# A change to a kernel

A Trainium2 kernel in raw Bass. Each change is traced through the code before it is run; then its result is given, and at the end why.

## The inputs

From the reference program:

~~~python
D_MODEL = 1024
BATCH = 1
SEQ = 256
DEPTH = 1
POOL_WINDOWS = (2, 4, 8, 16)
POOL_GROUPS = len(POOL_WINDOWS)
POOL_GROUP_W = 128
POOL_W = POOL_GROUPS * POOL_GROUP_W
GDN_HEADS = 8
GDN_DK = 128
GDN_DV = 128
GDN_W = GDN_HEADS * GDN_DK
GDN_CONV = 4
GDN_CHUNK = 64
N_BRANCH = 2
IN_SPLITS = (POOL_W,
             POOL_W + 3 * GDN_W,
             POOL_W + 4 * GDN_W,
             POOL_W + 4 * GDN_W + GDN_HEADS,
             POOL_W + 4 * GDN_W + 2 * GDN_HEADS)
IN_W = POOL_W + 4 * GDN_W + 2 * GDN_HEADS + N_BRANCH * D_MODEL
N_EXPERTS = 32
TOP_K = 4
EXPERT_HIDDEN = D_MODEL
SWIGLU_LIMIT = 7.0
SWIGLU_ALPHA = 1.702
MOE_BLOCK = 128
RMS_EPS = 1e-6
ADA_INIT_SCALE = 0.5
kernel_name = "hybrid_pool_gdn_moe_adaln"
_drawn_inputs = setup_inputs
def setup_inputs(seed: int = 0) -> dict:
    key = jax.random.key(seed)
    ks = jax.random.split(key, 26)
    L, D = DEPTH, D_MODEL
    nrm = lambda k, shape: jax.random.normal(k, shape, jnp.float32)
    fan = lambda k, shape, fan_in: nrm(k, shape) * fan_in ** -0.5
    dt = jnp.exp(jax.random.uniform(ks[11], (L, GDN_HEADS), jnp.float32,
                                    minval=math.log(1e-3), maxval=math.log(1e-1)))
    return {
        "x": nrm(ks[0], (BATCH, SEQ, D)),
        "c": nrm(ks[1], (BATCH, D)),
        "ada_w": fan(ks[2], (L, D, 6 * D), D) * ADA_INIT_SCALE,
        "ada_b": 0.01 * nrm(ks[3], (L, 6 * D)),
        "norm_mix_g": 1.0 + 0.05 * nrm(ks[4], (L, D)),
        "norm_ffn_g": 1.0 + 0.05 * nrm(ks[5], (L, D)),
        "w_in": fan(ks[6], (L, D, IN_W), D),
        "conv_w": fan(ks[7], (L, GDN_CONV, 3 * GDN_W), GDN_CONV),
        "pool_w": fan(ks[8], (L, POOL_GROUPS, POOL_GROUP_W, POOL_GROUP_W), POOL_GROUP_W),
        "pool_scale": 1.0 + 0.05 * nrm(ks[9], (L, POOL_W)),
        "a_log": jnp.log(jax.random.uniform(ks[10], (L, GDN_HEADS), jnp.float32, minval=1.0, maxval=16.0)),
        "dt_bias": dt + jnp.log(-jnp.expm1(-dt)),
        "gdn_norm_g": 1.0 + 0.05 * nrm(ks[12], (L, GDN_DV)),
        "w_pool_out": fan(ks[13], (L, POOL_W, D), POOL_W),
        "w_gdn_out": fan(ks[14], (L, GDN_W, D), GDN_W),
        "w_out": fan(ks[15], (L, D, D), D),
        "router_w": fan(ks[16], (L, D, N_EXPERTS), D),
        "router_b": 0.01 * nrm(ks[17], (L, N_EXPERTS)),
        "exp_w1": fan(ks[18], (L, N_EXPERTS, D, 2 * EXPERT_HIDDEN), D),
        "exp_b1": 0.01 * nrm(ks[19], (L, N_EXPERTS, 2 * EXPERT_HIDDEN)),
        "exp_w2": fan(ks[20], (L, N_EXPERTS, EXPERT_HIDDEN, D), EXPERT_HIDDEN),
        "exp_b2": 0.01 * nrm(ks[21], (L, N_EXPERTS, D)),
        "final_norm_g": 1.0 + 0.05 * nrm(ks[22], (D,)),
    }
def setup_inputs(seed=0):
    import zlib
    import numpy as np
    out = dict(_drawn_inputs(seed))
    spreads = {}
    factors = {'ada_b': 3.364,
     'norm_mix_g': 3.447,
     'pool_scale': 5.152,
     'a_log': 3.572,
     'gdn_norm_g': 7.455,
     'router_b': 49.232,
     'exp_b1': 64.0,
     'exp_b2': 64.0,
     'norm_ffn_g': 8.0}
    for name, (base, spread) in spreads.items():
        noise = np.random.default_rng([zlib.crc32(name.encode()), seed]).standard_normal(out[name].shape)
        drawn = base * np.exp(spread * noise) if base else spread * noise
        out[name] = __import__('jax').numpy.asarray(drawn.astype(out[name].dtype))
    for name, factor in factors.items():
        out[name] = (out[name] * factor).astype(out[name].dtype)
    return out
~~~

## The kernel

This version passes the check below. Parts that the changes do not touch are left out, as marked.

~~~python
from contextlib import ExitStack
import numpy as np
import concourse.bass as bass
from concourse import mybir
F32 = mybir.dt.float32
I32 = mybir.dt.int32
U32 = mybir.dt.uint32
ALU = mybir.AluOpType
ACT = mybir.ActivationFunctionType
AX = mybir.AxisListType
P = 128
D = 1024
S = 256
T = S // P
KC = D // P
HEADS = 8
HG = 4
HALF = P // 2
POOL_BANK = (2, 0, 1, 3)
LEVELS = (8, 16, 32, 64)
OCT = 8
# ... lines 22 to 25 left out
E = 32
TOPK = 4
SLOTS = 64
MAX_BLOCKS = E + TOPK * S // SLOTS
# ... lines 30 to 42 left out
ROW_G2 = 64
ROW_POOL = 72
ROW_GDN = 76
ROWS = 77
# ... lines 47 to 54 stand in the diff
CONST_W = _at
def constants():
    c = np.zeros((P, CONST_W), np.float32)
    r, q = np.meshgrid(np.arange(P), np.arange(P), indexing="ij")
    near = (r // HALF == q // HALF) & (r <= q)
    def put(name, a):
        o, w = CONST[name]
        c[:, o:o + w] = a
    put("ident", r == q)
    put("ones", 1.0)
    put("firsts", r[:, :1] % 32 == 0)
    put("causal", r <= q)
    put("near", near)
# ... lines 68 to 77 stand in the diff
    put("expert", (r[:, :E] % SLOTS == e) & (r[:, :E] % SLOTS < E))
    put("row", np.arange(P)[:, None])
    put("sixteen", r[:, :16] % 32 == q[:, :16])
    put("pick", np.arange(63) == 31)
    put("qscale", np.where(np.arange(P) % 32 < HEADS // 4, P, 1)[:, None])
    t = np.arange(16)
    put("count", np.concatenate([1.0 / np.minimum(t + 1, w) for w in WINDOWS]))
    return c
def program(nc, x, c, ada_w, ada_b, norm_mix_g, norm_ffn_g, w_in, conv_w, pool_w, pool_scale, a_log,
            dt_bias, gdn_norm_g, w_pool_out, w_gdn_out, w_out, router_w, router_b, exp_w1, exp_b1,
            exp_w2, exp_b2, final_norm_g, const, out):
    with ExitStack() as ctx:
# ... lines 90 to 92 left out
        def sem(name):
            return ctx.enter_context(nc.semaphore(name))
# ... lines 95 to 98 left out
        qkv = sb("qkv", [P, 24, S])
        region_y = sb("region_y", [P, KC, S])
        region_z = sb("region_z", [P, HEADS, S])
        work = sb("work", [P, 9728])
# ... lines 103 to 116 left out
        def const_tile(name):
            o, w = CONST[name]
            return consts[:, o:o + w]
        ident = const_tile("ident")
        ones = const_tile("ones")
        def over_heads(tile):
            return tile.unsqueeze(1).to_broadcast([P, HG, P])
        def per_head(a):
            return a.unsqueeze(2).to_broadcast([P, HG, P])
# ... lines 126 to 129 left out
        sq = work[:, 0:4096].rearrange("p (i n) -> p i n", i=8)
        norms = work[:, 0:S]
        u_pool = work[:, 4096:5120].rearrange("p (g s) -> p g s", g=4)
        pool_a = work[:, 5120:6144].rearrange("p (g s) -> p g s", g=4)
        pool_b = work[:, 6144:7168].rearrange("p (g s) -> p g s", g=4)
        y_pool = work[:, 7168:8192].rearrange("p (g s) -> p g s", g=4)
        pw = work[:, 8192:8704].rearrange("p (g n) -> p g n", g=4)
        wba = work[:, 8704:8960].rearrange("p (c n) -> p c n", c=KC)
        rows = work[:, 8832:8960]
        conv_rows = work[:, 8960:9088]
        ba_strips = work[:, 8960:9216]
        ada_row = [qkv[:, i:i + 2, :].rearrange("p a s -> p (a s)") for i in (20, 22)]
        ada_sum = region_z[:, :, :].rearrange("p (b a h) s -> p b a (h s)", b=2, a=2)
        def matrices(tensor, i):
# ... lines 144 to 150 stand in the diff
        oct_inv = oct_tiles[:, 64:128].rearrange("p (t h j) -> p t h j", t=T, h=HG)
        oct_all = oct_tiles[:, 64:128].rearrange("p (b j) -> p b j", j=OCT)
        oct_step = oct_tiles[:, 128:192].rearrange("p (b j) -> p b j", j=OCT)
        state = work[:, 9216:9728].rearrange("p (h n) -> p h n", h=HG)
# ... lines 155 to 157 left out
        o_sq = work[:, 0:2048].rearrange("p (b n) -> p b n", b=4)
# ... lines 159 to 163 left out
        gt1_row = work[:, 5120:6144]
        h2 = v_of.rearrange("p h s -> p (h s)").rearrange("p (t d) -> p t d", t=T)
        m = 0
        def take(n, parts=P):
            nonlocal m
            a = work[0:parts, m:m + n]
# ... lines 170 to 202 left out
        each4 = b8[:, 1280:1536].rearrange("p (t r e) -> p t r e", t=T, r=TOPK)
        expw = b8[:, 452:468].rearrange("p (t n) -> p t n", t=T)
        bank = [ctx.enter_context(nc.psum_tensor(f"bank{i}", [P, 512], F32)) for i in range(8)]
        def pair(i):
# ... lines 207 to 212 stand in the diff
        rows_in = sem("rows_in")
        c_in = sem("c_in")
        tables_in = sem("tables_in")
        x_in = sem("x_in")
# ... lines 217 to 255 left out
        act_norm = sem("act_norm")
# ... lines 257 to 266 left out
        act_decay = sem("act_decay")
        pool_decay = sem("pool_decay")
        vec_l = sem("vec_l")
        vec_kq = sem("vec_kq")
        pe_nat = sem("pe_nat")
# ... lines 272 to 277 stand in the diff
        pe_oct = sem("pe_oct")
        pe_invT = sem("pe_invT")
        act_invT = sem("act_invT")
        pe_prod = sem("pe_prod")
# ... lines 282 to 354 left out
        def cut(w, lo, n=CW):
            return w[0, :, lo:lo + n].rearrange("(c p) n -> p c n", p=P)
# ... lines 357 to 359 left out
        for half in range(2):
            ada = [("ada", cut(ada_w, CW * (half + 2 * i))) for i in range(2)]
            chunks += ada if half else ada + [("qkv", cut(w_in, COL_QKV + CW * i)) for i in range(2)]
# ... lines 363 to 374 left out
        for n, (kind, _) in enumerate(chunks):
# ... lines 376 to 396 left out
        def start_of(eng, n):
            return eng.value_load(blocks_i[0:1, bass.ds(n + P, 1)], min_val=0, max_val=S - SLOTS)
        @block.sync
        def _(sp):
# ... lines 401 to 404 left out
            for n, (kind, src) in enumerate(chunks):
# ... lines 406 to 430 left out
            for i in range(2):
                at = slice(i * SLOTS, i * SLOTS + E)
                sp.dma_start(b1_rows[at, :], exp_b1[0][:, i * D:(i + 1) * D]).then_inc(b_in, 16)
                sp.dma_start(b2_rows[at, :], exp_b2[0][:, i * 512:(i + 1) * 512]).then_inc(b_in, 16)
# ... lines 435 to 439 left out
            for i in range(2 * T):
                cut_ = slice((i % 2) * 512, (i % 2 + 1) * 512)
# ... lines 442 to 445 left out
        def _(pool):
# ... lines 447 to 454 left out
            for i in range(8):
                pool.wait_ge(act_silu, i + 1)
                src = qkv[:, 2 * i:2 * i + 2, :].rearrange("p a s -> p (a s)")
                nc.gpsimd.tensor_tensor(sq[:, i, :], src, src, ALU.mult).then_inc(pool_sq, 1)
# ... lines 459 to 478 stand in the diff
                nc.gpsimd.tensor_tensor(o_sq[:, b, :], o_flat[:, b, :], o_flat[:, b, :], ALU.mult).then_inc(pool_osq, 1)
            pool.wait_ge(act_spread, 4)
            pool.wait_ge(vec_h2, 1)
            nc.gpsimd.tensor_tensor(h2[:, 0, :], h2[:, 0, :], shift_row, ALU.add).then_inc(pool_h2, 1)
        @block.scalar
        def _(act):
# ... lines 485 to 489 left out
            for row, src, n in ((ROW_G1, norm_mix_g, 8), (ROW_G2, norm_ffn_g, 8), (ROW_POOL, pool_scale, 4),
                                (ROW_GDN, gdn_norm_g, 1)):
                act.dma_start(rows[row:row + n, :], src.rearrange("l (r n) -> (l r) n", n=P)).then_inc(rows_in, 16)
# ... lines 493 to 502 left out
            for i, n in enumerate(chunk_no["ada"]):
                act.wait_ge(used[n], 1)
                at_least(act, pe_adacol, i // 2)
                nc.scalar.activation(ada_row[i % 2], bank[5][:, :], ACT.Copy).then_inc(act_adarow, 1)
            for i in range(12):
                if i == 11:
                    act.wait_ge(pe_bastrips, 1)
                    nc.scalar.activation(ba_strips, bank[5][:, 0:S], ACT.Copy).then_inc(act_bastrips, 1)
# ... lines 511 to 526 left out
            nc.scalar.activation(norms, bank[4][:, 0:S], ACT.Sqrt, scale=const_tile("qscale"),
                                 bias=small[:, 17:18]).then_inc(act_norm, 1)
# ... lines 529 to 536 left out
            for g in range(2):
                for t in range(T):
                    act.wait_ge(vec_darg, 4 * g + t + 1)
                    nc.scalar.activation(decay[:, t], decay[:, t], ACT.Exp, scale=-1.0).then_inc(act_decay, 1)
# ... lines 541 to 544 left out
                def gt1_copy(i):
                    act.wait_ge(pe_spread, i + 2)
                    nc.scalar.activation(gt1_row[:, i * 512:(i + 1) * 512], bank[6][:, :],
                                         ACT.Copy).then_inc(act_gt1, 1)
                if g:
                    gt1_copy(0)
                act.wait_ge(act_ba, 3)
# ... lines 552 to 558 stand in the diff
                    act.wait_ge(pe_nat, 2 * g + 2 - t)
                    for out_, b, what in ((kbg if t else kdec, 3 * t + 1, BEG if t else KDF), (vb, 3 * t + 2, BETA)):
                        for h in range(HG):
                            ins = nc.scalar.activation(out_[:, t, h], quad(b)[:, h], ACT.Copy,
                                                       scale=heads_in[:, what, t, HG * g + h:HG * g + h + 1])
                    ins.then_inc(act_nat2, 1)
                if g:
# ... lines 566 to 580 stand in the diff
                    nc.scalar.activation(vb[:, t], quad(3 * t), ACT.Copy).then_inc(act_u, 1)
                z_copy(2 * g + 1)
                if g:
                    gate1_copy(0)
                act.wait_ge(pe_qs, g + 1)
                for h in range(HG):
                    ins = nc.scalar.activation(o_nat[:, g, 1, h], quad(3)[:, h], ACT.Copy,
                                               scale=heads_in[:, EG, 1, HG * g + h:HG * g + h + 1])
                ins.then_inc(act_qs, 1)
# ... lines 590 to 599 left out
            for i, row in enumerate((scale_row, shift_row)):
                act.wait_ge(pe_spread, i + 4)
                for h in range(2):
                    at = slice(h * SLOTS, (h + 1) * SLOTS)
                    nc.scalar.activation(row.rearrange("q (c p) -> q p c", c=KC)[:, at, :],
                                         bank[4 + 2 * i + h][:, :].rearrange("q (p c) -> q p c", c=KC),
                                         ACT.Copy).then_inc(act_spread, 1)
# ... lines 607 to 610 left out
            def copy_x1T(n):
                act.wait_ge(pe_x1T, n + 1)
                nc.scalar.activation(x1T[:, 4 * (n % 2):4 * (n % 2) + 4, (n // 2) * P:(n // 2 + 1) * P],
                                     bank[n][:, :].rearrange("p (f s) -> p f s", f=4), ACT.Copy).then_inc(act_x1T, 1)
# ... lines 615 to 629 left out
            nc.scalar.activation(gt2_row, bank[6][:, :], ACT.Copy).then_inc(act_gt2, 1)
            act.wait_ge(vec_logits, 2)
            nc.scalar.activation(expw[:, :, 0:4], expw[:, :, 0:4], ACT.Exp).then_inc(act_top, 1)
            def gathered(m):
                act.wait_ge(pe_gather, m + 1)
                at_least(act, pe_xturn, m)
                nc.scalar.activation(x_nat, bank[3][:, :], ACT.Copy).then_inc(act_xnat, 1)
            def turned_x(m):
                act.wait_ge(pe_xturn, m + 1)
                nc.scalar.activation(xT.rearrange("p c a s -> p (c a s)"), bank[3][:, :], ACT.Copy).then_inc(act_xT, 1)
            def turned_act(n, b):
                act.wait_ge(pe_actT, 2 * n + b + 1)
                nc.scalar.activation(actT[:, b].rearrange("p c a s -> p (c a s)"), bank[b][:, 0:256],
                                     ACT.Copy).then_inc(act_actT, 1)
            def serve(n, last=False):
# ... lines 645 to 651 left out
                nc.scalar.activation(wselT, bank[2][:, 0:T * P], ACT.Copy).then_inc(act_selT, 1)
# ... lines 653 to 674 left out
        def _(pe):
# ... lines 676 to 710 left out
            nc.tensor.transpose(bank[7][:, 0:8], rows[ROW_C:ROW_C + 8, :], ident[0:8, 0:8]).then_inc(pe_c, 1)
# ... lines 712 to 726 left out
            nc.tensor.transpose(bank[0][:, 128:128 + 96], conv_rows[0:96, :], ident[0:96, 0:96]).then_inc(pe_rows, 1)
# ... lines 728 to 855 left out
            for r in range(4):
                if r:
                    pe.wait_ge(vec_norm, 4 * r)
                for j in range(4):
                    at = slice(32 * j, 32 * j + 32)
                    mm = nc.tensor.matmul(bank[4 + j][:, 0:S],
                                          ident[at, 32 * j + r:32 * j + r + 1].to_broadcast([32, P]), norms[at, :],
# ... lines 863 to 870 left out
            def z_tile(i, a, lo=0, hi=KC):
                n = chunk_no["z"][i // 2]
                j = 2 * (i % 2) + a
                if a == 0 and lo == 0:
                    arrived(n)
                    pe.wait_ge(*((act_z, i) if i else (vec_mod2, 1)))
                for k in range(lo, hi):
                    mm = nc.tensor.matmul(pair(7)[:, a, :], w_slot(n, j, k), hT[:, k, :],
                                          start=(k == 0), stop=(k == KC - 1))
                if a and hi == KC:
# ... lines 881 to 897 left out
            def spread(cols_, half, b):
                for j in range(4):
                    f = 4 * half + j
                    mm = nc.tensor.matmul(bank[b][:, j * P:(j + 1) * P], cols_[:, f:f + 1].to_broadcast([P, P]), ident,
                                          start=True, stop=True)
                return mm
            for g in range(2):
                hs = [HG * g + h for h in range(HG)]
                lo, hi = slice(0, HALF), slice(HALF, P)
                for t in range(T):
                    b = 2 * g + t
                    tok = slice(t * P, (t + 1) * P)
# ... lines 910 to 922 left out
                    def grow(t):
                        pe.wait_ge(vec_diag, 2 * g + t + 1)
                        nc.tensor.matmul(quad(3 * t)[:, :, hi], ones[hi, :], prod[hi, t, :, hi], start=True, stop=True)
                        nc.tensor.matmul(quad(3 * t)[lo, :, lo], ones[lo, lo], prod[lo, t, :, lo],
                                         start=True, stop=True)
                        nc.tensor.matmul(quad(3 * t)[hi, :, lo], ones[lo, lo], prod[lo, t, :, hi],
# ... lines 929 to 943 left out
                else:
                    for k in range(KC):
                        mm = nc.tensor.matmul(bank[6][:, 0:E], mod[:, 24 + k:25 + k].to_broadcast([P, P]), rw[:, k, :],
                                              start=(k == 0), stop=(k == KC - 1))
                    mm.then_inc(pe_spread, 1)
                def turn_l(t):
                    for h in range(HG):
                        mm = nc.tensor.transpose(quad(3)[:, h], decay[:, t, h], ident)
                    mm.then_inc(pe_lT, 1)
                pe.wait_ge(vec_oct, g + 1)
                nc.tensor.matmul(bank[0][:, :], const_tile("octs"), prod[:, 0].rearrange("p h n -> p (h n)"),
                                 start=True, stop=True).then_inc(pe_oct, 1)
                pe.wait_ge(vec_darg, 4 * g + 4)
                turn_l(1)
# ... lines 958 to 964 stand in the diff
                    for h in hs:
                        mm = nc.tensor.transpose(quad(3 * t + 2)[:, h % HG], v_of[:, h, t * P:(t + 1) * P], ident)
                    mm.then_inc(pe_nat, 1)
                z_tile(2 * g + 1, 0)
                if g:
                    gt1_half(1)
                for t in range(T):
# ... lines 972 to 990 stand in the diff
                        pe.wait_ge(act_prod, 8 * g + 2 * i + t + 1)
# ... lines 992 to 1008 stand in the diff
                    for h in range(HG):
                        mm = nc.tensor.matmul(quad(3 * t)[:, h], invT[:, t, h], vb[:, t, h], start=True, stop=True)
                    if t:
                        for h in range(HG):
                            mm = nc.tensor.matmul(quad(3 * t + 1)[:, h], kbg[:, t, h], invT[:, t, h],
# ... lines 1014 to 1016 left out
                for h in range(HG):
                    mm = nc.tensor.matmul(quad(2)[:, h], kdec[:, 0, h], vb[:, 0, h], start=True, stop=True)
                mm.then_inc(pe_o, 1)
                for h in range(HG):
                    mm = nc.tensor.matmul(quad(1)[:, h], decayT[:, 0, h], vb[:, 0, h], start=True, stop=True)
# ... lines 1022 to 1026 left out
                for h in range(HG):
                    mm = nc.tensor.matmul(quad(5)[:, h], kbg[:, 1, h], state[:, h], start=True, stop=True)
# ... lines 1029 to 1037 left out
                for h in range(HG):
                    mm = nc.tensor.matmul(quad(4)[:, h], decayT[:, 1, h], vb[:, 1, h], start=True, stop=True)
# ... lines 1040 to 1052 left out
            for h in range(HEADS):
                for t in range(T):
                    mm = nc.tensor.transpose(pair(h // 2)[:, h % 2, t * P:(t + 1) * P],
                                             o_nat[:, h // HG, t, h % HG], ident)
# ... lines 1057 to 1068 left out
            def mix_out(n, lo=0, hi=KC):
                t, h = n // 2, n % 2
                for k in range(lo, hi):
# ... lines 1072 to 1076 left out
                if hi == KC:
                    mm.then_inc(pe_mo, 1)
            def turn_x1(n):
                t, h = n // 2, n % 2
                pe.wait_ge(vec_x1, n + 1)
                for j in range(4):
                    f = 4 * h + j
                    mm = nc.tensor.transpose(bank[n][:, j * P:(j + 1) * P], xt[:, t, f * P:(f + 1) * P], ident)
# ... lines 1085 to 1125 left out
                mm = nc.tensor.matmul(bank[5][:, t * E:(t + 1) * E], const_tile("before"), mask[:, t, :],
                                      start=True, stop=(t == 0))
# ... lines 1128 to 1188 left out
            def w2_chunk(n, b, e, last=False):
                pe.wait_ge(act_actT, 2 * n + b + 1)
                pe.wait_ge(landed[4 + b], 16 * (e + USES + 1))
                for h in range(2):
                    if last and b and h:
                        pe.wait_ge(last_in, 16)
                    for c in range(2):
                        for o in range(2):
                            lo = c * D + o * 512
# ... lines 1198 to 1201 left out
            def combine(n, last=False):
                pe.wait_ge(vec_y, n + 1)
                pe.wait_ge(act_selT, n + 1)
                for t in range(T):
                    for h in range(2):
                        at = slice(h * SLOTS, (h + 1) * SLOTS)
# ... lines 1208 to 1211 left out
            def biases_out():
                pe.wait_ge(vec_route, 1)
                pe.wait_ge(vec_b2, 2)
                for t in range(T):
                    for h in range(2):
                        at = slice(h * SLOTS, h * SLOTS + E)
# ... lines 1218 to 1286 left out
        def _(dve):
            chain = [0]
            def link(*steps):
                for ins in steps:
                    chain[0] += 1
                    ins.then_inc(vec_chain, 1)
                dve.wait_ge(vec_chain, chain[0])
            tt, ts, stt = nc.vector.tensor_tensor, nc.vector.tensor_scalar, nc.vector.scalar_tensor_tensor
# ... lines 1295 to 1298 left out
            for t in range(T):
                ts(xt[:, t, :], xt[:, t, :], stat[:, 0, 2 + t:3 + t], None, ALU.mult).then_inc(vec_xn, 1)
# ... lines 1301 to 1304 left out
            def ada_sums(n, place):
# ... lines 1306 to 1309 left out
                for k in range(KC):
                    half = ada_sum[:, n % 2, k % 2, :]
                    if k > 1:
                        dve.wait_ge(vec_adastep, KC * n + k - 1)
                        ins = stt(half, w[:, k, :], c_act[:, k:k + 1], half, ALU.mult, ALU.add)
                    else:
                        ins = ts(half, w[:, k, :], c_act[:, k:k + 1], None, ALU.mult)
                    ins.then_inc(vec_adastep, 1)
# ... lines 1318 to 1320 left out
            for half in range(2):
                at = slice(4 * half, 4 * half + 4)
                dve.wait_ge(pe_adacol, half + 1)
# ... lines 1324 to 1328 left out
                dve.wait_ge(pe_xT, half + 1)
                for f in range(4 * half, 4 * half + 4):
                    ins = ts(hT[:, f, :], turned(f), scale1[:, f:f + 1], mod[:, f:f + 1], ALU.mult, ALU.add)
                    ins.then_inc(vec_hT, 1)
            for i in range(12):
                dve.wait_ge(pe_pair, i + 1)
                src = pair(i % 4)
                for j in range(TAPS - 1, -1, -1):
                    shift = TAPS - 1 - j
                    steps = []
                    for a in range(2):
# ... lines 1340 to 1343 left out
                        else:
                            steps.append(stt(qkv[:, f, shift:S], src[:, a, 0:S - shift], w, qkv[:, f, shift:S],
# ... lines 1346 to 1356 left out
            tt(heads_in[:, APLUS], bank[4][:, 0:32].rearrange("p (t n) -> p t n", t=T)[:, :, 8:16],
               small[:, 0:8].unsqueeze(1).to_broadcast([P, T, HEADS]), ALU.add).then_inc(vec_ba, 1)
# ... lines 1359 to 1365 left out
            for i in range(4):
                dst, w = held[i % 2], 2 ** i
                link(tt(dst[:, i:4, w:S], src[:, i:4, w:S], src[:, i:4, 0:S - w], ALU.add),
                     copy(dst[:, i:4, 0:w], src[:, i:4, 0:w]))
                src = dst
            counts = const_tile("count").rearrange("p (g n) -> p g n", g=4)
            dve.wait_ge(tables_in, 16)
            ts(small[:, 17:18], const_tile("qscale"), EPS, None, ALU.mult)
            for i, w in enumerate(WINDOWS):
                src = held[i % 2]
                link(tt(pool_b[:, i, 0:16], src[:, i, 0:16], counts[:, i, :], ALU.mult),
                     stt(pool_b[:, i, 16:S], src[:, i, 16:S], 1.0 / w, u_pool[:, i, 16:S], ALU.mult, ALU.subtract))
            tt(pool_b[:, :, 0:16], pool_b[:, :, 0:16], u_pool[:, :, 0:16], ALU.subtract).then_inc(vec_pooled, 1)
            dve.wait_ge(act_ba, 2)
            u, denom, z, z2, acc = (heads_in[:, what] for what in (EMAG, ONEP, LN1P, MAG, KDF))
            link(ts(denom, u, 2.0, None, ALU.add))
            link(recip(denom, denom), ts(heads_in[:, APLUS], heads_in[:, APLUS], 0.0, None, ALU.max))
            link(tt(z, u, denom, ALU.mult))
            link(tt(z2, z, z, ALU.mult))
            link(ts(acc, z2, 1.0 / 17, None, ALU.mult))
# ... lines 1386 to 1389 left out
            stt(heads_in[:, G], heads_in[:, LN1P], -1.0, small[:, 24:32].unsqueeze(1).to_broadcast([P, T, HEADS]),
# ... lines 1391 to 1394 left out
            for i in range(4):
                ins = ts(y_pool[:, i, :], pair(4 + i // 2)[:, i % 2, :], cols[:, ROW_POOL + i:ROW_POOL + i + 1], None,
                         ALU.mult)
            ins.then_inc(vec_ypool, 1)
# ... lines 1399 to 1401 left out
            dve.wait_ge(act_norm, 1)
# ... lines 1403 to 1408 left out
            for r in range(4):
                dve.wait_ge(pe_norm, r + 1)
                for j in range(4):
                    a = qkv[:, 4 * r + j, :]
                    tt(a, a, bank[4 + j][:, 0:S], ALU.mult).then_inc(vec_norm, 1)
# ... lines 1414 to 1429 left out
            for g in range(2):
                def head(what, t, h):
                    return heads_in[:, what, t, HG * g + h:HG * g + h + 1]
                lo, hi = slice(0, HALF), slice(HALF, P)
                def heads(what, t):
                    return per_head(heads_in[:, what, t, HG * g:HG * g + HG])
                for t in range(T):
                    for part, at, what in ((lo, lo, GC), (lo, hi, GCX), (hi, hi, GC)):
                        ins = tt(prod[part, t, :, at], ident[part, part].unsqueeze(1).to_broadcast([HALF, HG, HALF]),
                                 heads_in[part, what, t, HG * g:HG * g + HG].unsqueeze(2)
# ... lines 1440 to 1446 stand in the diff
                        ins = ts(decay[:, t, h], quad(3 * t)[:, h], head(GC, t, h), 0.0, ALU.subtract, ALU.max)
                    ins.then_inc(vec_darg, 1)
                for t in range(T):
                    dve.wait_ge(act_decay, 4 * g + t + 1)
                    dve.wait_ge(pe_kk, 2 * g + t + 1)
                    for h in range(HG):
                        ins = stt(decay[:, t, h], quad(3 * t + 1)[:, h], head(BETA, t, h), decay[:, t, h],
                                  ALU.mult, ALU.mult)
                    ins.then_inc(vec_l, 1)
                copy(oct_all, lane.unsqueeze(1).to_broadcast([P, 2 * HG, OCT]))
                for t in range(T):
                    for h in range(HG):
                        ts(decayT[:, t, h, lo], quad(3 * t)[:, h, lo], head(GC, t, h), 0.0, ALU.subtract, ALU.min)
# ... lines 1460 to 1468 stand in the diff
                   lane.unsqueeze(1).unsqueeze(3).to_broadcast([P, 2 * HG, OCT, OCT]), ALU.mult).then_inc(vec_oct, 1)
                dve.wait_ge(vec_oct, g + 1)
                for t in range(T):
# ... lines 1472 to 1474 left out
                rows_of = bank[0][:, :].rearrange("p (b i j) -> p b i j", i=OCT, j=OCT)
                for k in range(OCT - 1, 0, -1):
                    link(tt(oct_step[:, :, 0:k], oct_all[:, :, k:k + 1].to_broadcast([P, 2 * HG, k]),
                            rows_of[:, :, k, 0:k], ALU.mult))
# ... lines 1479 to 1486 stand in the diff
                    for k in range(KC):
                        ins = ts(rw[:, k, :], rw[:, k, :], scale2[:, k:k + 1], None, ALU.mult)
                    ins.then_inc(vec_rbias, 1)
                for i, s in enumerate(LEVELS):
                    for t in range(T):
# ... lines 1492 to 1504 stand in the diff
                dve.wait_ge(pe_o, 3 * g + 1)
                copy(state, quad(2)).then_inc(vec_state, 1)
                dve.wait_ge(pe_o, 3 * g + 2)
# ... lines 1508 to 1510 left out
                tt(vb[:, 1], vb[:, 1], quad(5), ALU.subtract).then_inc(vec_vnew, 1)
# ... lines 1512 to 1540 left out
            def half_of_sum(t):
                dve.wait_ge(act_x1sq, 2 * t + 1)
                ts(small[:, 18 + t:19 + t], stat[:, 1, 2 * t:2 * t + 1], 1.0 / D, EPS, ALU.mult, ALU.add)\
# ... lines 1544 to 1551 left out
            lanes = const_tile("iota")[:, 0:E]
            def choose(t):
# ... lines 1554 to 1558 left out
                link(tt(each4[:, t], lanes.unsqueeze(1).to_broadcast([P, TOPK, E]),
                        idx[:, t, 0:TOPK].unsqueeze(2).to_broadcast([P, TOPK, E]), ALU.is_equal))
                nc.vector.tensor_reduce(mask[:, t, :], each4[:, t].rearrange("p r e -> p e r"), AX.X, ALU.add)\
                    .then_inc(vec_mask, 1)
                ts(expw[:, t, 0:4], top[:, t, 0:4], top[:, t, 0:1], None, ALU.subtract).then_inc(vec_logits, 1)
# ... lines 1564 to 1578 left out
            slots = const_tile("iota")[:, 1:S + 1]
            def select(e, start):
                for t in range(T):
                    ins = ts(sel[:, t, :], slots[:, bass.ds(start, SLOTS)],
                             slot_of[:, t, bass.ds(e, 1)], None, ALU.is_equal)
                ins.then_inc(vec_sel, 1)
            def mark(e):
                ts(onehot, ones[:, 0:SLOTS], const_tile("expert")[:, bass.ds(e, 1)], None, ALU.mult)\
# ... lines 1587 to 1593 left out
            link(ts(counts_e[:, 0:1], bank[6][0:E, 0:1], float(SLOTS), 1.0, ALU.is_gt, ALU.add))
            for k in range(2, -(-S // SLOTS)):
                link(ts(counts_e[:, 1:2], bank[6][0:E, 0:1], float(SLOTS * k), None, ALU.is_gt))
                link(tt(counts_e[:, 0:1], counts_e[:, 0:1], counts_e[:, 1:2], ALU.add))
            ts(blocks_row, ones[0:E, :], counts_e[:, 0:1], None, ALU.mult).then_inc(vec_blocks, 1)
            dve.wait_ge(pe_route, 3)
            row = const_tile("row")
# ... lines 1601 to 1626 left out
            for h in range(2):
                at = slice(h * SLOTS, h * SLOTS + E)
                ins = tt(b2_rows[at, :], b2_rows[at, :], gt2_row[at, :], ALU.mult)
            ins.then_inc(vec_b2, 1)
            dve.wait_ge(pe_route, 5)
            copy(gatewT, bank[2][:, 0:S]).then_inc(vec_b2, 1)
            def gated(n, b):
                at_least(dve, vec_act, 2 * n + b - 1)
                src = bank[b][:, :].rearrange("p (i a) -> p a i", a=2)
                ts(glu[:, b, :], src[:, 0, :], LIMIT, None, ALU.min).then_inc(vec_glu, 1)
                ts(lin[:, b, :], src[:, 1, :], LIMIT, -LIMIT, ALU.min, ALU.max).then_inc(vec_lin, 1)
# ... lines 1638 to 1644 left out
            def serve(n, last=False):
# ... lines 1646 to 1649 left out
                for t in range(T):
                    ins = ts(wsel[:, t], slots[:, bass.ds(start, SLOTS)].unsqueeze(1).to_broadcast([P, 2, SLOTS]),
                             slot_of[:, t, bass.ds(e, 1)], gatew[:, t, bass.ds(e, 1)], ALU.is_equal, ALU.mult)
                ins.then_inc(vec_wsel, 1)
# ... lines 1654 to 1668 left out
            def add_experts(t, half):
                cut_ = slice(half * 512, (half + 1) * 512)
                dve.wait_ge(pe_moe, t + 1)
                tt(fin[:, t, cut_], bank[4 + 2 * t + half][:, :], xt[:, t, cut_], ALU.add).then_inc(vec_fin, 1)
# ... lines 1673 to 1713 left out
~~~

## The check

Each version is built for the chip and then run in the instruction-level simulator with its race detector on. The run must end, and the outputs must be finite and agree with the reference within bounds. A version can fail by a data race, a semaphore race, a deadlock, NaN or inf, wrong values, a read of memory that it has not written, or a refusal by the build. The simulator fills memory that was never written with NaN and refuses most reads of bytes that still belong to an earlier tile. The race detector takes semaphore waits and drains, with what follows from them, as order. Queue order serves between TensorE's matmuls and transposes, except in the row-tile case below; on another engine it does not order a compute instruction's write after an earlier compute instruction's read, whatever the distance. It also counts as data races, when nothing orders them, two engines on one PSUM bank and 32-partition quadrant, reads included; two matmuls from different row tiles of one tiling mode into one bank and quadrant; and two Pool instructions in which different Q7 cores both read or both write the same 16 partitions, the cores being counted from each operand's start partition. A wait on an engine's compute instruction covers its earlier compute instructions. Most reads of SBUF or PSUM bytes last written under another tensor's name are refused, padding included.

## Change 1, to the kernel above

~~~diff
--- before.py
+++ after.py
@@ -47,8 +47,8 @@
 CONST = {}
 _at = 0
 for _name, _w in (("ident", P), ("ones", P), ("firsts", 1), ("causal", P), ("near", P), ("cross", P), ("strict", P), ("before", P),
-                  ("octs", P), ("lane", OCT), ("off8T", P), ("off16T", P),
-                  ("off32T", P), ("off64T", P), ("iota", S + 1), ("row", 1),
+                  ("octs", P), ("octs64", HALF), ("lane", OCT), ("off8T", HALF), ("off16T", HALF),
+                  ("off32T", HALF), ("iota", S + 1), ("row", 1),
                   ("pick", 63), ("qscale", 1), ("count", len(WINDOWS) * 16), ("expert", E), ("sixteen", 2 * HEADS)):
     CONST[_name] = (_at, _w)
     _at += _w
@@ -68,10 +68,12 @@
     put("cross", np.where(q < HALF, -1.0 * ((r > q) & (r < HALF)), 1.0 * near))
     put("strict", r > q)
     put("before", r < q)
-    for s in LEVELS:
-        off = (r // (2 * s) == q // (2 * s)) & (q // s % 2 == 1) & (r // s % 2 == 0)
+    rh, qh = r[:, :HALF] % HALF, q[:, :HALF]
+    for s in LEVELS[:3]:
+        off = (rh // (2 * s) == qh // (2 * s)) & (qh // s % 2 == 1) & (rh // s % 2 == 0)
         put(f"off{s}T", off)
     put("octs", r // OCT == q // OCT)
+    put("octs64", rh // OCT == qh // OCT)
     put("lane", r[:, :OCT] % OCT == q[:, :OCT])
     put("iota", np.arange(S + 1))
     e = np.arange(E)[None, :]
@@ -144,7 +146,10 @@
             return tensor[:, i * 1024:(i + 1) * 1024].rearrange("p (t h n) -> p t h n", t=T, h=HG)
         decay = matrices(region_x, 0)
         decayT = matrices(region_x, 1)
-        lT, inv, invT, prod, off, eg_row, vb, kbg, kdec = (matrices(work, i) for i in range(9))
+        invT, prod, oct_diag, vb, kbg, kdec = (matrices(work, i) for i in (2, 3, 4, 6, 7, 8))
+        def halves(at):
+            return work[:, at:at + 512].rearrange("p (t h n) -> p t h n", t=T, h=HG)
+        lT, lT_cross, inv, invT_half, off, off_prod = (halves(at) for at in (0, 512, 1024, 1536, 4096, 4608))
         oct_of = prod[:, 0].rearrange("p h n -> p (h n)").rearrange("p (t h i j) -> p t h i j", t=T, h=HG, i=OCT)
         oct_tiles = prod[:, 1].rearrange("p h n -> p (h n)")
         oct_l = oct_tiles[:, 0:64].rearrange("p (t h j) -> p t h j", t=T, h=HG)
@@ -207,6 +212,8 @@
             return bank[i][:, :].rearrange("p (a s) -> p a s", a=2)
         def turned(f):
             return pair((1, 2, 6, 7)[f // 2])[:, f % 2, :]
+        def half_quad(i):
+            return bank[i][:, 0:HG * HALF].rearrange("p (h n) -> p h n", h=HG)
         def quad(i):
             return bank[i][:, :].rearrange("p (h n) -> p h n", h=HG)
         const_in = sem("const_in")
@@ -272,6 +279,7 @@
         act_nat2 = sem("act_nat2")
         pe_lT = sem("pe_lT")
         act_lT = sem("act_lT")
+        act_lTcross = sem("act_lTcross")
         pool_off = sem("pool_off")
         vec_inv = sem("vec_inv")
         vec_oct = sem("vec_oct")
@@ -459,20 +467,20 @@
             for g in range(2):
                 for t in range(T):
                     pool.wait_ge(vec_l, 2 * g + t + 1)
-                    nc.gpsimd.tensor_tensor(inv[:, t], decay[:, t], over_heads(const_tile("octs")),
+                    nc.gpsimd.tensor_tensor(oct_diag[:, t], decay[:, t], over_heads(const_tile("octs")),
                                             ALU.mult).then_inc(pool_off, 1)
                 for t in range(T):
                     pool.wait_ge(act_decay, 4 * g + 2 + t + 1)
                     nc.gpsimd.tensor_tensor(decayT[:, t], decayT[:, t], over_heads(const_tile("causal")),
                                             ALU.mult).then_inc(pool_decay, 1)
-                for i, s in enumerate(LEVELS):
+                for i, s in enumerate(LEVELS[:3]):
                     for t in (range(T) if i else (1, 0)):
                         if i:
                             pool.wait_ge(pe_prod, 8 * g + 2 * (i - 1) + t + 1)
                         else:
                             pool.wait_ge(act_lT, 2 * g + 2 - t)
-                        nc.gpsimd.tensor_tensor(off[:, t], lT[:, t], over_heads(const_tile(f"off{s}T")),
-                                                ALU.mult).then_inc(pool_off, 1)
+                        nc.gpsimd.tensor_tensor(off[:, t], lT[:, t], const_tile(f"off{s}T").unsqueeze(1)
+                                                .to_broadcast([P, HG, HALF]), ALU.mult).then_inc(pool_off, 1)
             pool.wait_ge(vec_w, 2)
             for b in range(4):
                 pool.wait_ge(vec_o, b + 1)
@@ -552,7 +560,11 @@
                 act.wait_ge(vec_beg, 1)
                 def lT_copy(t):
                     act.wait_ge(pe_lT, 2 * g + 2 - t)
-                    nc.scalar.activation(lT[:, t], quad(3), ACT.Copy).then_inc(act_lT, 1)
+                    for half in (slice(0, HALF), slice(HALF, P)):
+                        ins = nc.scalar.activation(lT[half, t], quad(3)[half, :, half], ACT.Copy)
+                    ins.then_inc(act_lT, 1)
+                    nc.scalar.activation(lT_cross[0:HALF, t], quad(3)[0:HALF, :, HALF:P],
+                                         ACT.Copy).then_inc(act_lTcross, 1)
                 lT_copy(1)
                 lT_copy(0)
                 for t in (1, 0):
@@ -566,15 +578,14 @@
                     gt1_copy(1)
                 for t in range(T):
                     act.wait_ge(pe_invT, 2 * g + t + 1)
-                    nc.scalar.activation(invT[:, t], quad(3 * t + 2), ACT.Copy).then_inc(act_invT, 1)
+                    nc.scalar.activation(invT_half[:, t], half_quad(3 * t + 2), ACT.Copy).then_inc(act_invT, 1)
                 for i, s in enumerate(LEVELS):
                     for t in range(T):
                         act.wait_ge(pe_prod, 8 * g + 2 * i + t + 1)
                         if s < HALF:
-                            ins = nc.scalar.activation(prod[:, t], quad(3 * t + 1), ACT.Copy)
+                            ins = nc.scalar.activation(off_prod[:, t], half_quad(3 * t + 1), ACT.Copy)
                         else:
-                            ins = nc.scalar.activation(prod[HALF:P, t, :, 0:HALF], quad(3 * t + 1)[HALF:P, :, 0:HALF],
-                                                       ACT.Copy)
+                            ins = nc.scalar.activation(off_prod[HALF:P, t], half_quad(3 * t + 1)[HALF:P], ACT.Copy)
                         ins.then_inc(act_prod, 1)
                 for t in range(T):
                     act.wait_ge(pe_uw, 2 * g + t + 1)
@@ -958,7 +969,7 @@
                 for t in (1, 0):
                     for h in hs:
                         nc.tensor.transpose(quad(3 * t + 1)[:, h % HG], k_of[:, h, t * P:(t + 1) * P], ident)
-                pe.wait_ge(act_lT, 2 * g + 1)
+                pe.wait_ge(act_lTcross, 2 * g + 1)
                 turn_l(0)
                 for t in (1, 0):
                     pe.wait_ge(vec_kq, 2 * g + t + 1)
@@ -972,19 +983,25 @@
                     pe.wait_ge(vec_inv, 10 * g + t + 1)
                     pe.wait_ge(act_nat2, 2 * g + 2 - t)
                     for h in range(HG):
-                        mm = nc.tensor.transpose(quad(3 * t + 2)[:, h], inv[:, t, h], ident)
+                        for half in (lo, hi):
+                            mm = nc.tensor.matmul(half_quad(3 * t + 2)[half, h], inv[half, t, h], ident[half, half],
+                                                  start=True, stop=True)
                     mm.then_inc(pe_invT, 1)
                 for i, s in enumerate(LEVELS):
                     z_tile(2 * g + 1, 1, 2 * i, 2 * i + 2)
                     for t in range(T):
-                        pe.wait_ge(pool_off, 10 * g + 2 + 2 * i + (t + 1 if i else 2 - t))
+                        if s < HALF:
+                            pe.wait_ge(pool_off, 8 * g + 2 + 2 * i + (t + 1 if i else 2 - t))
+                        else:
+                            pe.wait_ge(act_lTcross, 2 * g + 2)
                         pe.wait_ge(vec_inv, 10 * g + 2 * i + t + 1)
                         for h in range(HG):
                             if s < HALF:
-                                mm = nc.tensor.matmul(quad(3 * t + 1)[:, h], off[:, t, h], inv[:, t, h],
-                                                      start=True, stop=True)
+                                for half in (lo, hi):
+                                    mm = nc.tensor.matmul(half_quad(3 * t + 1)[half, h], off[half, t, h], inv[half, t, h],
+                                                          start=True, stop=True)
                             else:
-                                mm = nc.tensor.matmul(quad(3 * t + 1)[hi, h, lo], off[lo, t, h, hi], inv[lo, t, h, lo],
+                                mm = nc.tensor.matmul(half_quad(3 * t + 1)[hi, h], lT_cross[lo, t, h], inv[lo, t, h],
                                                       start=True, stop=True)
                         mm.then_inc(pe_prod, 1)
                     for t in range(T):
@@ -992,17 +1009,18 @@
                         if i == 0:
                             pe.wait_ge(act_invT, 2 * g + t + 1)
                         if s < HALF:
-                            part = lo if 2 * s == HALF else slice(0, P)
                             for h in range(HG):
-                                nc.tensor.matmul(quad(3 * t)[part, h, part], invT[part, t, h, part],
-                                                 prod[part, t, h, part], start=True, stop=True)
+                                for half in (lo,) if 2 * s == HALF else (lo, hi):
+                                    nc.tensor.matmul(half_quad(3 * t)[half, h], invT_half[half, t, h],
+                                                     off_prod[half, t, h], start=True, stop=True)
                             for h in range(HG):
-                                mm = nc.tensor.matmul(quad(3 * t + 2)[:, h], prod[:, t, h], invT[:, t, h],
-                                                      start=True, stop=True)
+                                for half in (lo, hi):
+                                    mm = nc.tensor.matmul(half_quad(3 * t + 2)[half, h], off_prod[half, t, h],
+                                                          invT_half[half, t, h], start=True, stop=True)
                         else:
                             for h in range(HG):
-                                mm = nc.tensor.matmul(quad(3 * t + 2)[lo, h, hi], prod[hi, t, h, lo], invT[hi, t, h, hi],
-                                                      start=True, stop=True)
+                                mm = nc.tensor.matmul(half_quad(3 * t + 2)[lo, h], off_prod[hi, t, h],
+                                                      invT[hi, t, h, hi], start=True, stop=True)
                         mm.then_inc(pe_corr, 1)
                 for t in range(T):
                     pe.wait_ge(vec_inv, 10 * g + 8 + t + 1)
@@ -1440,7 +1458,7 @@
                                  .to_broadcast([HALF, HG, HALF]), ALU.mult)
                     ins.then_inc(vec_diag, 1)
                 lane = const_tile("lane")
-                octs = const_tile("octs").rearrange("p (b j) -> p b j", j=OCT)
+                octs = const_tile("octs64").rearrange("p (b j) -> p b j", j=OCT)
                 for t in range(T):
                     dve.wait_ge(pe_grow, 2 * g + t + 1)
                     for h in range(HG):
@@ -1460,9 +1478,12 @@
                         ins = ts(decayT[:, t, h, hi], quad(3 * t)[:, h, hi], head(GCX, t, h), 0.0,
                                  ALU.subtract, ALU.min)
                     ins.then_inc(vec_darg, 1)
-                for t in range(T):
-                    dve.wait_ge(pool_off, 10 * g + t + 1)
-                    link(nc.vector.tensor_reduce(oct_l[:, t], inv[:, t].rearrange("p h (b j) -> p h j b", j=OCT),
+                if g == 0:
+                    dve.wait_ge(act_norm, 1)
+                    nc.vector.memset(invT[hi, :, :, lo], 0.0)
+                for t in range(T):
+                    dve.wait_ge(pool_off, 8 * g + t + 1)
+                    link(nc.vector.tensor_reduce(oct_l[:, t], oct_diag[:, t].rearrange("p h (b j) -> p h j b", j=OCT),
                                                  AX.X, ALU.add))
                 tt(oct_of.rearrange("p t h i j -> p (t h) i j"),
                    oct_l.rearrange("p t h j -> p (t h) j").unsqueeze(2).to_broadcast([P, 2 * HG, OCT, OCT]),
@@ -1479,8 +1500,8 @@
                     link(tt(oct_all[:, :, 0:k], oct_all[:, :, 0:k], oct_step[:, :, 0:k], ALU.subtract))
                 for t in range(T):
                     tt(inv[:, t].rearrange("p h (b j) -> p h b j", j=OCT),
-                       oct_inv[:, t].unsqueeze(2).to_broadcast([P, HG, P // OCT, OCT]),
-                       octs.unsqueeze(1).to_broadcast([P, HG, P // OCT, OCT]), ALU.mult).then_inc(vec_inv, 1)
+                       oct_inv[:, t].unsqueeze(2).to_broadcast([P, HG, HALF // OCT, OCT]),
+                       octs.unsqueeze(1).to_broadcast([P, HG, HALF // OCT, OCT]), ALU.mult).then_inc(vec_inv, 1)
                 if g == 0:
                     dve.wait_ge(pe_spread, 1)
                     tt(rb[:, :], rb[:, :], bank[6][:, 0:E], ALU.add)
@@ -1492,13 +1513,15 @@
                         dve.wait_ge(vec_inv, 10 * g + 2 * i + t + 1)
                         dve.wait_ge(pe_corr, 8 * g + 2 * i + t + 1)
                         if 2 * s < HALF:
-                            tt(inv[:, t], inv[:, t], quad(3 * t), ALU.subtract)
+                            tt(inv[:, t], inv[:, t], half_quad(3 * t), ALU.subtract)
+                            ins = tt(invT_half[:, t], invT_half[:, t], half_quad(3 * t + 2), ALU.subtract)
                         elif 2 * s == HALF:
-                            tt(inv[lo, t, :, lo], inv[lo, t, :, lo], quad(3 * t)[lo, :, lo], ALU.subtract)
-                        if s < HALF:
-                            ins = tt(invT[:, t], invT[:, t], quad(3 * t + 2), ALU.subtract)
+                            tt(inv[lo, t], inv[lo, t], half_quad(3 * t)[lo], ALU.subtract)
+                            for half in (lo, hi):
+                                ins = tt(invT[half, t, :, half], invT_half[half, t], half_quad(3 * t + 2)[half],
+                                         ALU.subtract)
                         else:
-                            ins = tt(invT[lo, t, :, hi], invT[lo, t, :, hi], quad(3 * t + 2)[lo, :, hi], ALU.subtract)
+                            ins = ts(invT[lo, t, :, hi], half_quad(3 * t + 2)[lo], -1.0, None, ALU.mult)
                         ins.then_inc(vec_inv, 1)
                 dve.wait_ge(pe_uw, 2 * g + 2)
                 copy(kbg[:, 1], quad(4)).then_inc(vec_w, 1)
~~~

### Trace

**Step 1. Hunks in order.**
- Constants: `octs64` is added at width 64, `off8T`/`off16T`/`off32T` shrink to 64, and `off64T` goes.
- Aliases of `work`: `invT` 2048:3072, `prod` 3072:4096, `oct_diag` 4096:5120. The halves are `lT` 0:512, `lT_cross` 512:1024, `inv` 1024:1536, `invT_half` 1536:2048, `off` 4096:4608, `off_prod` 4608:5120. `eg_row` goes.
- `half_quad(i)`: first 256 columns of a bank. New semaphore `act_lTcross`.
- Pool: octet product into `oct_diag`; three levels instead of four.
- ACT: three copies per `lT_copy`, then half-width `invT_half` and `off_prod` copies.
- PE: half-tile matmuls, `pool_off` stride 8, last level on `lT_cross`.
- DVE: a memset of `invT[hi, :, :, lo]`, reduce from `oct_diag`, half-width updates, final assembly of `invT`.

**Step 2. Constants.** `rh` is p mod 64 and `qh` is 0..63, both [128,64], matching width HALF. For s=8, `off` selects rows in an even block and columns in the next odd one within the same half, as the old mask did inside each diagonal half. `octs64` rearranges to [P,8,8], and the `inv` write uses HALF // OCT = 8 blocks. Shapes agree. How the constants are cut into DMAs is left out. DVE has already passed `tables_in` and reads `lane` beside it.

**Step 3. `pool_off` counts.** Per g: 2 for `oct_diag` and 3×2 for `off`, total 8. For g=0, i=0, Pool runs t=1 (value 3) then t=0 (value 4). PE waits 0+2+0+(2-t): 4 for t=0, 3 for t=1. For i=1: 5, 6. For i=2: 7, 8. For g=1 the DVE reduce waits 9 and 10, and the last PE wait is 8+2+4+2=16. All match. At s=64 PE waits `act_lTcross` 2g+2, which is both copies of that g.

**Step 4. Other counts.** `vec_inv` gains 2 from the octets and one per (level, t), even where level 32 has a two-half loop, since only the last `ins` increments: 10 per g. `pe_prod`, `pe_corr` and `act_prod` stay at 8 per g. Pool waits `pe_prod` only up to level 1's value, which is correct for rewriting `off` before level 2.

**Step 5. Does `oct_diag` collide with `off` and `off_prod`?** `off[:, 1]` is 4352:4608, inside `oct_diag[:, 0]`. Pool writes it after `act_lT` 2g+1. That needs `pe_lT`, which PE issues after `pe.wait_ge(vec_oct, g + 1)`. DVE increments `vec_oct` after both reduces were passed by `link`. The reads are therefore finished. `off_prod` is written later still, after `pe_prod`.

**Step 6. The reverse, at g=1.** Pool overwrites `oct_diag` after `vec_l` 3. DVE reaches that instruction only after waiting `pe_corr` 8, which covers PE's reads of `off` and `off_prod`. ACT's writes of `off_prod` precede those reads through `act_prod`. Ordered.

**Step 7. First use of 4096:5120.** `u_pool` sits there. Its visible readers are DVE's pooling instructions, all earlier than `vec_l` 1 on DVE, and Pool's wait on that value covers them.

**Step 8. `lT_copy`.** `quad(3)[half, :, half]` and `lT[half, t]` are both [64,4,64]. Bank 3 is reused by `turn_l(0)` after `act_lTcross` 2g+1, and that increment is on the last of the three reads. Pool needs only the first two copies, and the `act_lT` increment is on the second. For g=1, is `lT` free? Pool's last read gives `pool_off` 8, which PE waits on before `pe_lT` 3. `lT_cross` is read by PE itself before that.

**Step 9. Half transposes.** `matmul(half_quad(3t+2)[half,h], inv[half,t,h], ident[half,half])` gives the transpose of each 64×64 block at the partitions of its own half. Are two row tiles in one bank and quadrant? Row tile lo writes quadrants 0 and 1, hi writes 2 and 3. No shared quadrant. Each is a complete `start=True` group, and the Trainium skill's PSUM page ("PSUM — Partial Sum Buffer") says `first_mm` clears bits only in the quadrants written, without touching data, so neighbouring heads survive.

**Step 10. Crossed tiles at s=64.** The product goes from rows lo to output hi in bank 3t+1, where level 32 wrote hi from rows hi. PE waited `act_prod` of level 32 in between, which follows that matmul's completion. The correction goes from rows hi to output lo in bank 3t+2, where level 32 wrote lo from rows lo. PE waits `vec_inv` 10g+7+t first, and DVE issues that after `pe_corr`. Both pairs are ordered, and the full-width `quad` writes come after `vec_inv` 10g+8+t+1.

**Step 11. Algebra.** Level s<64: `off`ᵀ·`inv` is L_off·inv. Then `invT_half`ᵀ·`off_prod` is inv·L_off·inv and the second matmul is its transpose. At 32, only `inv` lo is updated; the last level reads only `inv[lo]`. Last level: `lT_cross`ᵀ·`inv_lo` is L_hl·inv_lo, then times inv_hiᵀ yields the [lo,hi] block. `ts(..., -1.0, None, ALU.mult)` equals the old zero minus that product.

**Step 12. Is all of `invT` written before the full-width read?** [lo,lo] and [hi,hi] come at level 32, [lo,hi] at level 64, [hi,lo] from the memset. `pe.wait_ge(vec_inv, 10 * g + 8 + t + 1)` covers the earlier DVE memset. No printed line writes 2048:3072 between the passes of g, so the zeros hold for g=1; the left-out lines cannot be inspected.

**Step 13. Memset against `sq`.** 2048:3072 is part of `sq`, written by Pool and summed on PE. DVE waits `act_norm` 1, and ACT's Sqrt reads the sums in bank 4. ACT's own wait is left out, but its input must be the complete sum. The `norms` bytes 0:256 are not touched by DVE here.

**Step 14. `inv` and `invT_half` hazards.** DVE subtracts after `pe_corr`, whose increment follows PE's reads of both. `invT_half` is first written by ACT, and PE waits `act_invT` before the correction, so DVE's read is ordered through `pe_corr`. DVE's read after its own write is covered by `vec_inv` 10g+2i+t+1. At g=1 `invT` is rewritten after DVE had waited `pe_uw` 2.

**Step 15. Banks under two engines.** ACT reads bank 3t+1, and PE waits `act_prod` before the next level's product. DVE reads 3t and 3t+2, and PE waits `vec_inv` before the next correction. At i=0, t=1 the write to bank 3 follows `act_prod`, hence `lT_copy(0)`. The unwritten hi rows of `half_quad(3t)` at level 32 are not read.

**Step 16. Tail and operands.** `o_sq` 0:2048 is written after `vec_w` 2, which follows `pe_uw` 4 and all DVE reads. PSUM inputs are one per DVE instruction, Pool touches only SBUF, and start partitions are 0 or 64. `prod` is no longer written by ACT, and its octet parts remain fully written by DVE before the `octs` matmul.

**Step 17. Weighing.** No printed line yields a fault. The riskiest new access is `oct_diag` sharing bytes with `off`, closed by `pe.wait_ge(vec_oct, g + 1)` ahead of `turn_l(1)`; next is the zero block of `invT` kept across g, which rests partly on unseen lines. The forecast is a pass.

Verdict before the run: it passes the check (chance of passing: 88 in 100).

### Result

The version passed the check.

## Why change 1 passed

A near version failed with a data race:

~~~text
RaceCondition: Serialization hazard (Pool instruction with Q7 core 0 reading SBUF partitions 64-79 then Pool instruction with Q7 core 4 reading SBUF partitions 64-79): the earlier instruction is Pool instruction #24 and engine Pool is only synchronized with Pool instructions through #20 when the current instruction issues; two Q7 cores both reading, or both writing, the same 16 SBUF partitions at the same time can corrupt data and hang the Pool engine (seen on trn2 hardware). Make the Pool engine wait for the earlier instruction's completion before it issues the current one.
Earlier instruction:
[cut]
~~~

From that version to this one:

~~~diff
--- before.py
+++ after.py
@@ -147,5 +147,5 @@
         decay = matrices(region_x, 0)
         decayT = matrices(region_x, 1)
-        invT, prod, vb, kbg, kdec = (matrices(work, i) for i in (2, 3, 6, 7, 8))
+        invT, prod, oct_diag, vb, kbg, kdec = (matrices(work, i) for i in (2, 3, 4, 6, 7, 8))
         def halves(at):
             return work[:, at:at + 512].rearrange("p (t h n) -> p t h n", t=T, h=HG)
@@ -468,9 +468,6 @@
                 for t in range(T):
                     pool.wait_ge(vec_l, 2 * g + t + 1)
-                    for half in (slice(0, HALF), slice(HALF, P)):
-                        ins = nc.gpsimd.tensor_tensor(inv[half, t], decay[half, t, :, half],
-                                                      const_tile("octs64")[half, :].unsqueeze(1)
-                                                      .to_broadcast([HALF, HG, HALF]), ALU.mult)
-                    ins.then_inc(pool_off, 1)
+                    nc.gpsimd.tensor_tensor(oct_diag[:, t], decay[:, t], over_heads(const_tile("octs")),
+                                            ALU.mult).then_inc(pool_off, 1)
                 for t in range(T):
                     pool.wait_ge(act_decay, 4 * g + 2 + t + 1)
@@ -1487,5 +1484,5 @@
                 for t in range(T):
                     dve.wait_ge(pool_off, 8 * g + t + 1)
-                    link(nc.vector.tensor_reduce(oct_l[:, t], inv[:, t].rearrange("p h (b j) -> p h j b", j=OCT),
+                    link(nc.vector.tensor_reduce(oct_l[:, t], oct_diag[:, t].rearrange("p h (b j) -> p h j b", j=OCT),
                                                  AX.X, ALU.add))
                 tt(oct_of.rearrange("p t h i j -> p (t h) i j"),
~~~

The place that could most easily have broken is Pool's octet product. The change makes most tiles of this stage half as wide and splits the matmuls on them into 64-partition halves, but this product stays full width: `nc.gpsimd.tensor_tensor(oct_diag[:, t], decay[:, t], over_heads(const_tile("octs")), ALU.mult)`. Its operands start at partition 0, like Pool's other products in this loop, which include `decayT[:, t]` and `off[:, t]`. Each Q7 core therefore keeps the same 16 partitions from one instruction to the next.

The near version used `inv[half, t]`, `decay[half, t, :, half]` and `const_tile("octs64")[half, :]`. With `half` equal to `slice(HALF, P)`, core 0 serves partitions 64-79. In an instruction starting at 0, core 4 serves them. The message reports this pair, with Pool synchronized only through #20 when the earlier instruction is #24. Core 0 on partitions 64-79 means that #24 starts at partition 64, and the only printed Pool instructions that do so are the high-half octet products. The later one, with core 4 there, starts at 0. The rule comes from the description of the check and from the message.

Full width needs a [P, HG, P] target, hence `oct_diag`, whose bytes `off` and `off_prod` reuse. `link` on the reduces, `vec_oct`, and then `pe.wait_ge(vec_oct, g + 1)` before `turn_l(1)` order that reuse. `dve.wait_ge(pe_corr, 8 * g + 2 * i + t + 1)` orders the return at the next `g`.

On a chip. No chip run of this version is shown, and a pass in the simulator leaves that open.

The trace in hindsight. The forecast was right. Steps 5 and 6 decided it by closing the reuse of `oct_diag`'s bytes. Step 16 says "Pool touches only SBUF, and start partitions are 0 or 64" but never applies core counting. In the changed Pool loop every start is 0, and that removes the hazard the near run hit.

Step 11 is loose: "L_hl·inv_lo, then times inv_hiᵀ" should be (L_hl·inv_lo)ᵀ·inv_hiᵀ. Its result, the [lo,hi] block, stands. The counts recompute: `pool_off` 4, 3, 9, 10 and 16, and 10 `vec_inv` increments per `g`.

Steps 2, 12 and 13 rested partly on left-out lines: the constant loads, writers of `invT`'s bytes, and ACT's wait before Sqrt. The pass settles these for the simulator.

To carry over. When Pool work is split into partition halves, compare the start partition of every operand with those of neighbouring Pool instructions. If the starts differ and nothing makes Pool wait, two Q7 cores can meet on the same 16 partitions.
